# A change to a kernel

A Trainium2 kernel in raw Bass. Each change is traced through the code before it is run; then its result is given, and at the end why.

## The inputs

From the reference program:

~~~python
D_MODEL = 1024
BATCH = 1
SEQ = 256
DEPTH = 2
CHUNK = 64
HEAD_DIM = 64
N_Q_HEADS = D_MODEL // HEAD_DIM
GQA_GROUP = 8
N_KV_HEADS = N_Q_HEADS // GQA_GROUP
WINDOW = 128
WIN_CHUNKS = WINDOW // CHUNK
ROPE_THETA = 10000.0
CONV_CHANNELS = D_MODEL
CONV_WIDTH = 31
D_FF = 2816
FFN_CONV_WIDTH = 3
EPS = 1e-5
NEG_INF = -1e30
ATTN_W = N_Q_HEADS * HEAD_DIM
KV_W = N_KV_HEADS * HEAD_DIM
IN_PROJ = ATTN_W + 2 * KV_W + 2 * CONV_CHANNELS + 2 * D_MODEL
SPLITS = (ATTN_W, ATTN_W + KV_W, ATTN_W + 2 * KV_W, ATTN_W + 2 * KV_W + 2 * CONV_CHANNELS)
kernel_name = 'hybrid_swa_sink_conformer_conv_convffn'
_drawn_inputs = setup_inputs
def setup_inputs(seed: int = 0) -> dict:
    key = jax.random.key(seed)
    ks = jax.random.split(key, 20)
    f32 = jnp.float32
    def nrm(k, shape, scale):
        return jax.random.normal(k, shape, f32) * scale
    x = jax.random.normal(ks[0], (BATCH, SEQ, D_MODEL), f32)
    stream_offset = jax.random.randint(ks[1], (BATCH,), 0, 64, dtype=jnp.int32) * CHUNK
    positions = stream_offset[:, None] + jnp.arange(SEQ, dtype=jnp.int32)[None, :]
    return {
        'x': x,
        'positions': positions,
        'attn_norm_g': 1.0 + nrm(ks[2], (DEPTH, D_MODEL), 0.02),
        'w_in': nrm(ks[3], (DEPTH, D_MODEL, IN_PROJ), D_MODEL ** -0.5),
        'attn_sinks': nrm(ks[4], (DEPTH, N_Q_HEADS), 0.5),
        'w_attn_o': nrm(ks[5], (DEPTH, ATTN_W, D_MODEL), ATTN_W ** -0.5),
        'conv_dw_w': nrm(ks[6], (DEPTH, CONV_WIDTH, CONV_CHANNELS), CONV_WIDTH ** -0.5),
        'conv_dw_b': nrm(ks[7], (DEPTH, CONV_CHANNELS), 0.02),
        'conv_ln_g': 1.0 + nrm(ks[8], (DEPTH, CONV_CHANNELS), 0.02),
        'conv_ln_b': nrm(ks[9], (DEPTH, CONV_CHANNELS), 0.02),
        'w_conv_o': nrm(ks[10], (DEPTH, CONV_CHANNELS, D_MODEL), CONV_CHANNELS ** -0.5),
        'w_out': nrm(ks[11], (DEPTH, D_MODEL, D_MODEL), D_MODEL ** -0.5),
        'ffn_norm_g': 1.0 + nrm(ks[12], (DEPTH, D_MODEL), 0.02),
        'w_ffn_up': nrm(ks[13], (DEPTH, D_MODEL, 2 * D_FF), D_MODEL ** -0.5),
        'ffn_dw_w': nrm(ks[14], (DEPTH, FFN_CONV_WIDTH, 2 * D_FF), FFN_CONV_WIDTH ** -0.5),
        'ffn_dw_b': nrm(ks[15], (DEPTH, 2 * D_FF), 0.02),
        'w_ffn_down': nrm(ks[16], (DEPTH, D_FF, D_MODEL), D_FF ** -0.5),
        'final_norm_g': 1.0 + nrm(ks[17], (D_MODEL,), 0.02),
    }
def setup_inputs(seed=0):
    import zlib
    import numpy as np
    out = dict(_drawn_inputs(seed))
    spreads = {}
    factors = {'attn_norm_g': 4.548,
     'attn_sinks': 8.0,
     'conv_dw_b': 2.673,
     'conv_ln_g': 4.945,
     'conv_ln_b': 5.633,
     'ffn_norm_g': 2.891,
     'ffn_dw_b': 2.8,
     'final_norm_g': 2.871}
    for name, (base, spread) in spreads.items():
        noise = np.random.default_rng([zlib.crc32(name.encode()), seed]).standard_normal(out[name].shape)
        drawn = base * np.exp(spread * noise) if base else spread * noise
        out[name] = __import__('jax').numpy.asarray(drawn.astype(out[name].dtype))
    for name, factor in factors.items():
        out[name] = (out[name] * factor).astype(out[name].dtype)
    return out
~~~

## The kernel

This version passes the check below. Parts that the changes do not touch are left out, as marked.

~~~python
import concourse.bass as bass
from concourse import mybir
from contextlib import ExitStack
DEPTH, D_MODEL, SEQ = 2, 1024, 256
CHUNK, HEAD_DIM, N_HEADS, N_KV = 64, 64, 16, 2
CONV_WIDTH, D_FF = 31, 2816
THETA, EPS = 10000.0, 1e-5
P = 128
NT = D_MODEL // P
T = SEQ
FT = D_FF // P
N_CHUNKS = SEQ // CHUNK
N_PAIRS = N_HEADS // 2
GROUPS = N_CHUNKS * N_KV
GROUP_PAIRS = N_PAIRS // N_KV
BLOCKS = 16
UNIT = BLOCKS * P
RING = 3
U_GLU, U_KV, U_Q, U_GATE = 0, 8, 9, 13
U_AO, U_CO, U_OUT, U_FFN = 21, 25, 29, 33
FFN_STEPS = FT // 2
UNITS = U_FFN + 3 * FFN_STEPS
AHEAD = 2
USES = UNITS // RING
PA_G, PA_CB, PA_LG, PA_LB, PA_FG = 0, 8, 16, 24, 32
PA_CW = 40
PA_SINK = PA_CW + NT * CONV_WIDTH
PA_FW = PA_SINK + N_PAIRS
NPAR = PA_FW + 2 * FT * 4
C_FREQ, C_EPS, C_HALFPI, C_SWAP, C_ID = 0, 1, 2, 4, 132
NCONST = 260
TAPS = CONV_WIDTH
CONV_STEPS = TAPS * NT // 2
ROUNDING = 1.5 * 2.0 ** 23
PI_BELOW = 3.1415925
ANGLE_SCALES = (2 ** 20, 2 ** 10, 1)
TABLE_STEPS = 4 + 5 * len(ANGLE_SCALES)
# ... lines 38 to 40 left out
    for _ in range(2):
# ... lines 42 to 45 left out
def hybrid_encoder(nc, x_in, pos_in, const_in, par_in, gf_in, w_in, y_out):
    f32, f32r, i32 = mybir.dt.float32, mybir.dt.float32r, mybir.dt.int32
    ALU, ACT, AX = mybir.AluOpType, mybir.ActivationFunctionType, mybir.AxisListType
    ctx = ExitStack()
    with ctx:
        def sb(name, shape, dt=f32):
            return ctx.enter_context(nc.sbuf_tensor(name, shape, dt))
        def pb(name):
            return ctx.enter_context(nc.psum_tensor(name, [P, 2, T], f32))
        def sem(name):
            return ctx.enter_context(nc.semaphore(name))
        raw = [sb(f"raw{s}", [P, UNIT]) for s in range(RING)]
        whi = [sb(f"whi{s}", [P, UNIT], f32r) for s in range(RING)]
        wlo = [sb(f"wlo{s}", [P, UNIT], f32r) for s in range(RING)]
        x = sb("x", [P, NT, T])
        hh, hl = sb("hh", [P, NT, T], f32r), sb("hl", [P, NT, T], f32r)
        oh, ol = sb("oh", [P, NT, T], f32r), sb("ol", [P, NT, T], f32r)
        uh, ul = sb("uh", [P, NT, T], f32r), sb("ul", [P, NT, T], f32r)
        fh, fl = oh[:, 0:4, :], ol[:, 0:4, :]
        const = sb("const", [P, NCONST])
        ones = sb("ones", [P, P])
        par_all = sb("par_all", [P, DEPTH * NPAR])
        gf = sb("gf", [P, NT])
# ... lines 69 to 74 left out
        sq = qk[:, 0:2048].rearrange("p (n t) -> p n t", n=NT)
        h32 = qk[:, 2048:4096].rearrange("p (n t) -> p n t", n=NT)
# ... lines 77 to 83 left out
        less_top = sb("less_top", [P, GROUPS, GROUP_PAIRS, 2])
        mass = sb("mass", [P, GROUPS, GROUP_PAIRS, 2])
        whole, share = sb("whole", [P, GROUPS, GROUP_PAIRS]), sb("share", [P, GROUPS, GROUP_PAIRS])
        lnv, rstd, warm = sb("lnv", [P, T]), sb("rstd", [P, T]), sb("warm", [P, 1])
        qraw = [gate[:, 0, 4 + 2 * i:6 + 2 * i, :] for i in range(2)]
        rope_a = gate[:, 1, 4:6, :]
        up = gate[:, 0, 0:4, :].rearrange("p (a n) t -> p a n t", a=2)
        pos_i, turns = probs[0][:, 0:2, :].bitcast(i32), probsT[0][:, 2:4, :]
        ang, aabs = sb("ang", [P, 2, P])[:, :, :], sb("aabs", [P, 2, P])[:, :, :]
        pu = [pb(f"pu{s}") for s in range(RING)]
        ps = [pb(f"ps{i}") for i in range(2)]
        pt, po, pc = pb("pt"), pb("po"), pb("pc")
        down = [ps[0], ps[1], pt, pc]
        swish = [pt, pc]
        outputs = po[:, 0, :].rearrange("p (b t) -> p b t", b=GROUP_PAIRS)
        raw_in = [sem(f"raw_in{s}") for s in range(RING)]
        hi_ready = [sem(f"hi_ready{s}") for s in range(RING)]
        lo_ready = [sem(f"lo_ready{s}") for s in range(RING)]
        unit_done = [sem(f"unit_done{s}") for s in range(RING)]
        x_in_s = [sem(f"x_in{half}") for half in range(2)]
        c_in, pos_s, par_in_s = sem("const_in"), sem("pos_in"), sem("par_in")
        setup, table, act_table = sem("setup"), sem("table"), sem("act_table")
        par_ready, pad_zero = sem("par_ready"), sem("pad_zero")
        sq_ready, stat_done, ln_done, rstd_ready = sem("sq_ready"), sem("stat_done"), sem("ln_done"), sem("rstd_ready")
        h32_ready, hh_ready, hl_ready, x_ready = sem("h32_ready"), sem("hh_ready"), sem("hl_ready"), sem("x_ready")
# ... lines 109 to 113 left out
        xc_ready, t_ready, silu_ready, uh_ready, ul_ready = sem("xc_ready"), sem("t_ready"), sem("silu_ready"), sem("uh_ready"), sem("ul_ready")
# ... lines 115 to 117 left out
        y_ready, y_out_s = sem("y_ready"), sem("y_out")
        def uses(l, u):
            return l * USES + u // RING
        def finished(l, u):
            return uses(l, u) + 1
        def result_read(l, u):
            if u < U_KV:
                return u_ready, l * NT + u + 1
            if u < U_GATE:
# ... lines 127 to 134 left out
        block = ctx.enter_context(nc.Block())
        @block.sync
        def _(sp):
            for half in range(2):
                tiles = slice(NT // 2 * half, NT // 2 * half + NT // 2)
                sp.dma_start(x[:, tiles, :], x_in[:, tiles, :]).then_inc(x_in_s[half], 16)
            def load_unit(s, at):
                sp.dma_start(raw[s][:, :], w_in[at, :, :].rearrange("a p n -> p (a n)")).then_inc(raw_in[s], 16)
            for s in range(RING):
                load_unit(s, slice(s, s + 1))
            for r in range(1, DEPTH * USES):
                for s in range(RING):
                    sp.wait_ge(lo_ready[s], r)
                    load_unit(s, slice(r * RING + s, r * RING + s + 1))
            for half in range(2):
                sp.wait_ge(y_ready, NT // 2 * (half + 1))
                sp.dma_start(y_out[:, 4 * half:4 * half + 4, :], h32[:, 4 * half:4 * half + 4, :]).then_inc(y_out_s, 16)
            sp.wait_ge(y_out_s, 32)
        @block.gpsimd
        def _(pool):
            nc.gpsimd.memset(ones[:, :], 1.0 / D_MODEL).then_inc(setup, 1)
            nc.gpsimd.memset(upad[:, :, 0:CONV_WIDTH - 1], 0.0).then_inc(pad_zero, 1)
            def split_low(s, n):
                pool.wait_ge(hi_ready[s], n + 1)
                nc.gpsimd.tensor_tensor(wlo[s][:, :], raw[s][:, :], whi[s][:, :].bitcast(f32), ALU.subtract).then_inc(lo_ready[s], 1)
            for s in range(AHEAD):
                split_low(s, 0)
            for l in range(DEPTH):
                split_low(2, l * USES)
                for r in range(1, U_FFN // RING):
                    for s in range(RING):
                        split_low(s, l * USES + r)
# ... lines 167 to 171 left out
        @block.scalar
        def _(act):
            A = nc.scalar.activation
            act.dma_start(pos_i, pos_in.partition_broadcast(P)).then_inc(pos_s, 16)
            act.dma_start(const[:, :], const_in).then_inc(c_in, 16)
            act.dma_start(par_all[:, :], par_in).then_inc(par_in_s, 16)
            act.dma_start(gf[:, :], gf_in).then_inc(par_in_s, 16)
            def split_high(l, s, n):
                act.wait_ge(raw_in[s], (l * USES + n + 1) * 16)
                if l * USES + n > 0:
                    act.wait_ge(unit_done[s], l * USES + n)
                A(whi[s][:, :], raw[s][:, :], ACT.Copy).then_inc(hi_ready[s], 1)
            def next_high(l, u):
                if u + RING < UNITS:
                    split_high(l, (u + RING) % RING, (u + RING) // RING)
            def inverse_root(bank, stats, roots, out):
                A(warm[:, :], const[:, C_EPS:C_EPS + 1], ACT.Ln)
                act.wait_ge(stat_done, stats)
                A(lnv[:, :], bank, ACT.Ln, bias=const[:, C_EPS:C_EPS + 1]).then_inc(ln_done, 1)
                act.wait_ge(ln_done, roots)
                A(out, lnv[:, :], ACT.Exp, scale=-0.5).then_inc(rstd_ready, 1)
            def high_pair(high, ready, before, p, src):
                act.wait_ge(h32_ready, before + 2 * p + 2)
                A(high[:, 2 * p:2 * p + 2, :], src, ACT.Copy).then_inc(ready, 1)
            for p in range(NT // 2):
                act.wait_ge(x_in_s[p // 2], 16)
                A(sq[:, 2 * p:2 * p + 2, :], x[:, 2 * p:2 * p + 2, :], ACT.Square).then_inc(sq_ready, 1)
            act.wait_ge(c_in, 16)
            split_high(0, 0, 0)
            inverse_root(po[:, 0, :], 1, 1, po[:, 1, :])
            split_high(0, 1, 0)
            for l in range(DEPTH):
                par = par_all[:, l * NPAR:(l + 1) * NPAR]
                for p in range(NT // 2):
                    high_pair(hh, hh_ready, l * 2 * NT, p, down[p][:, :, :])
                split_high(l, 2, 0)
                for i in range(NT):
                    u = U_GLU + i
                    act.wait_ge(unit_done[u % RING], finished(l, u))
                    if i >= 2:
                        act.wait_ge(u_ready, l * NT + i - 1)
                    A(kvraw[:, i % 2, :], pu[u % RING][:, 1, :], ACT.Tanh, scale=0.5).then_inc(glu_tanh, 1)
                    if i == 2:
                        act.wait_ge(table, TABLE_STEPS)
                        A(sin[:, :], ang, ACT.Sin).then_inc(act_table, 1)
                        A(cos[:, :], aabs, ACT.Sin, scale=-1.0, bias=const[:, C_HALFPI:C_HALFPI + 1]).then_inc(act_table, 1)
# ... lines 218 to 280 left out
                    act.wait_ge(xc_ready, l * 4 + p + 1)
                    A(sq[:, 2 * p:2 * p + 2, :], cv[:, 2 * p:2 * p + 2, :], ACT.Square).then_inc(sq_ready, 1)
                next_high(l, U_AO + 2)
                inverse_root(ps[1][:, 0, :], l * 4 + 3, l * 3 + 2, ps[1][:, 1, :])
                for p in range(NT // 2):
                    act.wait_ge(t_ready, l * 4 + p + 1)
                    if p >= 2:
                        act.wait_ge(ul_ready, l * 8 + p - 1)
                    for t in (2 * p, 2 * p + 1):
                        last = A(swish[p % 2][:, t % 2, :], cv[:, t, :], ACT.Silu, scale=par[:, PA_LG + t:PA_LG + t + 1],
                                 bias=par[:, PA_LB + t:PA_LB + t + 1])
# ... lines 292 to 299 left out
                    A(sq[:, 2 * i:2 * i + 2, :], x[:, 2 * i:2 * i + 2, :], ACT.Square).then_inc(sq_ready, 1)
                    high_pair(uh, uh_ready, l * 2 * NT + NT, i, h32[:, 2 * i:2 * i + 2, :])
                    next_high(l, U_OUT + i)
                inverse_root(po[:, 0, :], l * 4 + 4, l * 3 + 3, rstd[:, :])
                def hidden_tile(k, ab, gcol, vcol, before=None, split=None):
                    act.wait_ge(up_ready, k + 1)
                    if before is not None:
# ... lines 307 to 337 left out
                if l < DEPTH - 1:
                    for s in range(AHEAD):
                        split_high(l, s, USES)
                for i in range(4):
                    act.wait_ge(x_ready, l * 8 + 4 + i + 1)
                    A(sq[:, 2 * i:2 * i + 2, :], x[:, 2 * i:2 * i + 2, :], ACT.Square).then_inc(sq_ready, 1)
                inverse_root(po[:, 0, :], l * 4 + 5, l * 3 + 4, po[:, 1, :])
        @block.vector
        def _(dve):
            V = nc.vector
            V.memset(vwin[CHUNK:P, 0, :], 0.0).then_inc(setup, 1)
            done = [0]
            def step(instruction):
                done[0] += 1
                instruction.then_inc(table, 1)
                dve.wait_ge(table, done[0])
            dve.wait_ge(pos_s, 16)
            dve.wait_ge(c_in, 16)
            step(V.tensor_copy(ang, pos_i))
            step(V.tensor_scalar(ang, ang, const[:, C_FREQ:C_FREQ + 1], None, ALU.mult))
            for scale in ANGLE_SCALES:
                parts = pi_parts(scale)
                step(V.tensor_scalar(turns, ang, 1.0 / sum(parts), ROUNDING, ALU.mult, ALU.add))
                step(V.tensor_scalar(turns, turns, -ROUNDING, None, ALU.add))
                for part in parts:
                    step(V.scalar_tensor_tensor(ang, turns, -part, ang, ALU.mult, ALU.add))
            step(V.tensor_scalar(ang, ang, PI_BELOW, -PI_BELOW, ALU.min, ALU.max))
            step(V.scalar_tensor_tensor(aabs, ang, -1.0, ang, ALU.mult, ALU.max))
            assert done[0] == TABLE_STEPS
            dve.wait_ge(par_in_s, 32)
            def normalise(l, gain, before, roots, hh_before):
                dve.wait_ge(rstd_ready, roots)
                def low(p):
                    dve.wait_ge(hh_ready, hh_before + p + 1)
                    V.tensor_tensor(hl[:, 2 * p:2 * p + 2, :], down[p][:, :, :],
                                    hh[:, 2 * p:2 * p + 2, :].bitcast(f32), ALU.subtract).then_inc(hl_ready, 1)
                for p in range(NT // 2):
                    for t in (2 * p, 2 * p + 1):
                        V.scalar_tensor_tensor(down[p][:, t % 2, :], x[:, t, :], gain[:, t:t + 1], po[:, 1, :],
                                               ALU.mult, ALU.mult).then_inc(h32_ready, 1)
                    if p:
                        low(p - 1)
                low(NT // 2 - 1)
            for l in range(DEPTH):
                par = par_all[:, l * NPAR:(l + 1) * NPAR]
                V.tensor_scalar(par[:, PA_CW:PA_CW + NT * CONV_WIDTH], par[:, PA_CW:PA_CW + NT * CONV_WIDTH], 0.5, None, ALU.mult).then_inc(par_ready, 1)
                for pairs in (top, less_top):
                    for g in range(N_KV):
                        sinks = par[:, PA_SINK + GROUP_PAIRS * g:PA_SINK + GROUP_PAIRS * (g + 1)]
                        V.tensor_copy(pairs[:, N_CHUNKS * g:N_CHUNKS * (g + 1), :, 1],
                                      sinks.unsqueeze(1).to_broadcast([P, N_CHUNKS, GROUP_PAIRS])).then_inc(par_ready, 1)
                normalise(l, par[:, PA_G:PA_G + NT], l * 2 * NT, l * 3 + 1, l * 8)
                dve.wait_ge(pad_zero, 1)
                dve.wait_ge(par_ready, l * 5 + 5)
                def glu(i):
# ... lines 393 to 428 left out
                        rows = slice(64 * odd, 64 * odd + 64)
                        split = [v[rows].rearrange("p n (c t) -> p n c t", c=N_CHUNKS) for v in (a, b)]
                        V.tensor_tensor(outs[odd], split[0], split[1], ALU.add).then_inc(rope_done, 1)
                dve.wait_ge(act_table, l * 2 + 2)
                dve.wait_ge(kv_raw, l + 1)
                rotate(0, pu[U_KV % RING][:, 0:1, :], 1, HEAD_DIM ** -0.5, [kr[:, g:g + 1, :].rearrange("p n (c t) -> p n c t", c=N_CHUNKS) for g in range(N_KV)])
                conv(42, 47)
# ... lines 436 to 495 left out
                for p in range(NT // 2):
                    dve.wait_ge(silu_ready, l * 4 + p + 1)
                    V.tensor_copy(uh[:, 2 * p:2 * p + 2, :], swish[p % 2][:, :, :]).then_inc(uh_ready, 1)
                    dve.wait_ge(uh_ready, l * 8 + p + 1)
                    V.tensor_tensor(ul[:, 2 * p:2 * p + 2, :], swish[p % 2][:, :, :], uh[:, 2 * p:2 * p + 2, :].bitcast(f32),
                                    ALU.subtract).then_inc(ul_ready, 1)
                merge_attention(3)
                dve.wait_ge(ul_ready, l * 8 + 4)
                for bank in down:
                    last = V.memset(bank[:, :, :], 0.0)
                last.then_inc(down_zero, 1)
# ... lines 507 to 515 left out
                    V.scalar_tensor_tensor(hl[:, 2 * i:2 * i + 2, :], y, 0.5, hh[:, 2 * i:2 * i + 2, :].bitcast(f32),
                                           ALU.mult, ALU.subtract).then_inc(hl_ready, 1)
                def split_low(s, n):
                    dve.wait_ge(hi_ready[s], l * USES + n + 1)
                    V.tensor_tensor(wlo[s][:, :], raw[s][:, :], whi[s][:, :].bitcast(f32), ALU.subtract).then_inc(lo_ready[s], 1)
                def input_low(p):
                    dve.wait_ge(uh_ready, l * 8 + 4 + p + 1)
                    V.tensor_tensor(ul[:, 2 * p:2 * p + 2, :], h32[:, 2 * p:2 * p + 2, :],
                                    uh[:, 2 * p:2 * p + 2, :].bitcast(f32), ALU.subtract).then_inc(ul_ready, 1)
                for i in range(4):
# ... lines 526 to 584 left out
                for i in range(4):
                    if i < 3:
                        dve.wait_ge(down_done, l * 3 + i + 1)
                    else:
                        dve.wait_ge(unit_done[2], l * USES + USES)
                    x2 = x[:, 2 * i:2 * i + 2, :]
                    V.tensor_tensor(x2, down[i][:, :, :], x2, ALU.add).then_inc(x_ready, 1)
            dve.wait_ge(rstd_ready, DEPTH * 3 + 1)
            for t in range(NT):
                V.scalar_tensor_tensor(h32[:, t, :], x[:, t, :], gf[:, t:t + 1], po[:, 1, :], ALU.mult, ALU.mult).then_inc(y_ready, 1)
        @block.tensor
        def _(pe):
            MM = nc.tensor.matmul
# ... lines 598 to 600 left out
                MM(out, whi[s][:, w], lo, start=False, stop=False, skip_group_check=accumulate)
                return MM(out, wlo[s][:, w], hi, start=False, stop=stop, skip_group_check=accumulate)
            def unit(s, uses_before, hi, lo, ready=None, between=None):
                pe.wait_ge(hi_ready[s], uses_before + 1)
                pe.wait_ge(lo_ready[s], uses_before + 1)
                for m in range(2):
                    if m == 1 and between is not None:
                        between()
# ... lines 609 to 613 left out
            def sum_pair(bank, src, p, sem, value):
                pe.wait_ge(sem, value)
                for t in (2 * p, 2 * p + 1):
                    last = MM(bank, ones[:, :], src[:, t, :], start=(t == 0), stop=(t == NT - 1), skip_group_check=True)
                if p == NT // 2 - 1:
                    last.then_inc(stat_done, 1)
                return last
            pe.wait_ge(setup, 2)
            for p in range(NT // 2):
                sum_pair(po[:, 0, :], sq, p, sq_ready, p + 1)
            pe.wait_ge(c_in, 16)
            swap, ident = const[:, C_SWAP:C_SWAP + P], const[:, C_ID:C_ID + P]
            for l in range(DEPTH):
                def standard(u, hi, lo, ready=None, between=None):
                    if u >= RING:
                        pe.wait_ge(*result_read(l, u - RING))
                    unit(u % RING, uses(l, u), hi, lo, ready, between)
                def parts_ready(high, high_before, low, low_before):
                    def ready(p):
                        pe.wait_ge(high, high_before + p + 1)
                        pe.wait_ge(low, low_before + p + 1)
                    return ready
# ... lines 636 to 674 left out
                def square_pair(p):
                    sum_pair(ps[1][:, 0, :], sq, p, sq_ready, l * 12 + 4 + p + 1)
                h_ready = parts_ready(hh_ready, l * 8, hl_ready, l * 8)
                for i in range(NT):
                    standard(U_GLU + i, hh, hl, h_ready if i == 0 else None)
                standard(U_KV, hh, hl)
                standard(U_Q, hh, hl)
                pe.wait_ge(kv_raw, l + 1)
# ... lines 683 to 716 left out
                for p in range(NT // 2):
                    square_pair(p)
                standard(U_AO + 3, oh, ol)
                u_parts = parts_ready(uh_ready, l * 8, ul_ready, l * 8)
                for i in range(4):
                    standard(U_CO + i, uh, ul, u_parts if i == 0 else None)
                merged = parts_ready(hh_ready, l * 8 + 4, hl_ready, l * 8 + 4)
                for i in range(4):
                    standard(U_OUT + i, hh, hl, merged if i == 0 else None)
                    if i >= 1:
                        sum_pair(po[:, 0, :], sq, i - 1, sq_ready, l * 12 + 8 + i)
                scaled = parts_ready(uh_ready, l * 8 + 4, ul_ready, l * 8 + 4)
                standard(U_FFN, uh, ul, scaled, lambda: sum_pair(po[:, 0, :], sq, 3, sq_ready, l * 12 + 12))
                pe.wait_ge(down_zero, l + 1)
                standard(U_FFN + 1, uh, ul)
# ... lines 732 to 739 left out
                def ffn_step(j, parity):
                    k = j * 2 + l * FT
                    n = l * USES + j
                    pe.wait_ge(up_ready, k - 1)
                    unit(2, n + 10, uh, ul)
                    pe.wait_ge(up_ready, k)
                    unit(0, n + 11, uh, ul)
                    pe.wait_ge(hi_ready[1], n + 12)
                    pe.wait_ge(lo_ready[1], n + 12)
                    down_unit(1, k - 2, 1 - parity)
                for r in range(FFN_STEPS // 2):
                    ffn_step(r * 2 + 1, 1)
                    ffn_step(r * 2 + 2, 0)
                pe.wait_ge(hi_ready[2], (l + 1) * USES)
                pe.wait_ge(lo_ready[2], (l + 1) * USES)
                pe.wait_ge(fh_ready, (l + 1) * FT)
                pe.wait_ge(fl_ready, (l + 1) * FT)
                for i in range(4):
# ... lines 758 to 763 left out
                        last.then_inc(unit_done[2], 1)
                    if i >= 2:
                        sum_pair(po[:, 0, :], sq, i - 2, sq_ready, l * 12 + 12 + i - 1)
                for p in (2, 3):
                    sum_pair(po[:, 0, :], sq, p, sq_ready, l * 12 + 12 + p + 1)
def kernel(**inputs):
    import numpy as np
    import concourse.bacc as bacc
    from concourse.bass_utils import run_bass_kernel_spmd
    a = {n: np.ascontiguousarray(v) for n, v in inputs.items()}
    def columns(v):
        v = v.reshape(v.shape[:-1] + (v.shape[-1] // P, P))
        return np.moveaxis(v, -1, 0)
# ... lines 777 to 780 left out
        for at, name in ((PA_G, "attn_norm_g"), (PA_CB, "conv_dw_b"), (PA_LG, "conv_ln_g"), (PA_LB, "conv_ln_b"), (PA_FG, "ffn_norm_g")):
# ... lines 782 to 787 left out
        w_in = a["w_in"][l].reshape(NT, P, -1, P)
# ... lines 789 to 797 left out
        down = a["w_ffn_down"][l].reshape(FFN_STEPS, 2, P, D_MODEL)
# ... lines 799 to 809 left out
    const = np.zeros((P, NCONST), np.float32)
    d = np.arange(P)
    const[:, C_FREQ] = THETA ** (-(d % 32) / 32.0)
    const[d ^ 32, C_SWAP + d] = np.where(d % 64 < 32, -1.0, 1.0)
    const[d, C_ID + d] = 1.0
    const[:, C_EPS], const[:, C_HALFPI] = EPS, np.pi / 2
    arrays = {
        "x_t": np.ascontiguousarray(columns(a["x"][0]).transpose(0, 2, 1)),
        "positions": a["positions"].reshape(1, SEQ) if a["positions"].dtype == np.int32 else a["positions"],
        "const": const,
# ... lines 820 to 824 left out
    args = [nc.dram_tensor("in_" + n, v.shape, mybir.dt.from_np(v.dtype), kind="ExternalInput").ap() for n, v in arrays.items()]
    out = nc.dram_tensor("out_y", (P, NT, SEQ), mybir.dt.float32, kind="ExternalOutput").ap()
# ... lines 827 to 831 left out
~~~

## The check

Each version is built for the chip and then run in the instruction-level simulator with its race detector on. The run must end, and the outputs must be finite and agree with the reference within bounds. A version can fail by a data race, a semaphore race, a deadlock, NaN or inf, wrong values, a read of memory that it has not written, or a refusal by the build. The simulator fills memory that was never written with NaN and refuses most reads of bytes that still belong to an earlier tile. The race detector takes semaphore waits and drains, with what follows from them, as order. Queue order serves between TensorE's matmuls and transposes, except in the row-tile case below; on another engine it does not order a compute instruction's write after an earlier compute instruction's read, whatever the distance. It also counts as data races, when nothing orders them, two engines on one PSUM bank and 32-partition quadrant, reads included; two matmuls from different row tiles of one tiling mode into one bank and quadrant; and two Pool instructions in which different Q7 cores both read or both write the same 16 partitions, the cores being counted from each operand's start partition. A wait on an engine's compute instruction covers its earlier compute instructions. Most reads of SBUF or PSUM bytes last written under another tensor's name are refused, padding included.

## Change 1, to the kernel above

~~~diff
--- before.py
+++ after.py
@@ -21,14 +21,16 @@
 FFN_STEPS = FT // 2
 UNITS = U_FFN + 3 * FFN_STEPS
 AHEAD = 2
+PIECES = 4
+PIECE = UNIT // PIECES
 USES = UNITS // RING
 PA_G, PA_CB, PA_LG, PA_LB, PA_FG = 0, 8, 16, 24, 32
 PA_CW = 40
 PA_SINK = PA_CW + NT * CONV_WIDTH
 PA_FW = PA_SINK + N_PAIRS
 NPAR = PA_FW + 2 * FT * 4
-C_FREQ, C_EPS, C_HALFPI, C_SWAP, C_ID = 0, 1, 2, 4, 132
-NCONST = 260
+C_FREQ, C_EPS, C_HALFPI, C_SWAP, C_ID, C_GAIN = 0, 1, 2, 4, 132, 260
+NCONST = 276
 TAPS = CONV_WIDTH
 CONV_STEPS = TAPS * NT // 2
 ROUNDING = 1.5 * 2.0 ** 23
@@ -84,7 +86,7 @@
         less_top = sb("less_top", [P, GROUPS, GROUP_PAIRS, 2])
         mass = sb("mass", [P, GROUPS, GROUP_PAIRS, 2])
         whole, share = sb("whole", [P, GROUPS, GROUP_PAIRS]), sb("share", [P, GROUPS, GROUP_PAIRS])
-        lnv, rstd, warm = sb("lnv", [P, T]), sb("rstd", [P, T]), sb("warm", [P, 1])
+        lnv, rstd = sb("lnv", [P, T]), sb("rstd", [P, T])
         qraw = [gate[:, 0, 4 + 2 * i:6 + 2 * i, :] for i in range(2)]
         rope_a = gate[:, 1, 4:6, :]
         up = gate[:, 0, 0:4, :].rearrange("p (a n) t -> p a n t", a=2)
@@ -100,8 +102,10 @@
         hi_ready = [sem(f"hi_ready{s}") for s in range(RING)]
         lo_ready = [sem(f"lo_ready{s}") for s in range(RING)]
         unit_done = [sem(f"unit_done{s}") for s in range(RING)]
-        x_in_s = [sem(f"x_in{half}") for half in range(2)]
-        c_in, pos_s, par_in_s = sem("const_in"), sem("pos_in"), sem("par_in")
+        x_in_s = [sem(f"x_in{p}") for p in range(NT // 2)]
+        c_in, pos_s, gf_in_s = sem("const_in"), sem("pos_in"), sem("gf_in")
+        par_in_s = [sem(f"par_in{l}") for l in range(DEPTH)]
+        copied, x_kept, glu_scaled = sem("copied"), sem("x_kept"), sem("glu_scaled")
         setup, table, act_table = sem("setup"), sem("table"), sem("act_table")
         par_ready, pad_zero = sem("par_ready"), sem("pad_zero")
         sq_ready, stat_done, ln_done, rstd_ready = sem("sq_ready"), sem("stat_done"), sem("ln_done"), sem("rstd_ready")
@@ -120,6 +124,8 @@
             return l * USES + u // RING
         def finished(l, u):
             return uses(l, u) + 1
+        def split_count(n):
+            return n + PIECES
         def result_read(l, u):
             if u < U_KV:
                 return u_ready, l * NT + u + 1
@@ -135,32 +141,42 @@
         block = ctx.enter_context(nc.Block())
         @block.sync
         def _(sp):
-            for half in range(2):
-                tiles = slice(NT // 2 * half, NT // 2 * half + NT // 2)
-                sp.dma_start(x[:, tiles, :], x_in[:, tiles, :]).then_inc(x_in_s[half], 16)
             def load_unit(s, at):
                 sp.dma_start(raw[s][:, :], w_in[at, :, :].rearrange("a p n -> p (a n)")).then_inc(raw_in[s], 16)
-            for s in range(RING):
-                load_unit(s, slice(s, s + 1))
+            def load_piece(s, p):
+                at = slice(p * PIECE, (p + 1) * PIECE)
+                sp.dma_start(raw[s][:, at], w_in[s:s + 1, :, at].rearrange("a p n -> p (a n)")).then_inc(raw_in[s], 16)
+            for p in range(NT // 2):
+                sp.dma_start(x[:, 2 * p:2 * p + 2, :], x_in[:, 2 * p:2 * p + 2, :]).then_inc(x_in_s[p], 16)
+                load_piece(0, p)
+            for p in range(PIECES):
+                load_piece(1, p)
+            sp.dma_start(par_all[:, 0:NPAR], par_in[:, 0:NPAR]).then_inc(par_in_s[0], 16)
+            for p in range(PIECES):
+                load_piece(2, p)
             for r in range(1, DEPTH * USES):
                 for s in range(RING):
-                    sp.wait_ge(lo_ready[s], r)
+                    sp.wait_ge(lo_ready[s], split_count(r - 1))
                     load_unit(s, slice(r * RING + s, r * RING + s + 1))
-            for half in range(2):
-                sp.wait_ge(y_ready, NT // 2 * (half + 1))
-                sp.dma_start(y_out[:, 4 * half:4 * half + 4, :], h32[:, 4 * half:4 * half + 4, :]).then_inc(y_out_s, 16)
-            sp.wait_ge(y_out_s, 32)
+            for p in range(NT // 2):
+                sp.wait_ge(y_ready, 2 * p + 2)
+                sp.dma_start(y_out[:, 2 * p:2 * p + 2, :], h32[:, 2 * p:2 * p + 2, :]).then_inc(y_out_s, 16)
+            sp.wait_ge(y_out_s, 16 * (NT // 2))
         @block.gpsimd
         def _(pool):
             nc.gpsimd.memset(ones[:, :], 1.0 / D_MODEL).then_inc(setup, 1)
             nc.gpsimd.memset(upad[:, :, 0:CONV_WIDTH - 1], 0.0).then_inc(pad_zero, 1)
             def split_low(s, n):
-                pool.wait_ge(hi_ready[s], n + 1)
+                pool.wait_ge(hi_ready[s], split_count(n))
                 nc.gpsimd.tensor_tensor(wlo[s][:, :], raw[s][:, :], whi[s][:, :].bitcast(f32), ALU.subtract).then_inc(lo_ready[s], 1)
-            for s in range(AHEAD):
-                split_low(s, 0)
+            for s in range(RING):
+                for p in range(PIECES):
+                    at = slice(p * PIECE, (p + 1) * PIECE)
+                    pool.wait_ge(hi_ready[s], p + 1)
+                    nc.gpsimd.tensor_tensor(wlo[s][:, at], raw[s][:, at], whi[s][:, at].bitcast(f32), ALU.subtract).then_inc(lo_ready[s], 1)
             for l in range(DEPTH):
-                split_low(2, l * USES)
+                if l > 0:
+                    split_low(2, l * USES)
                 for r in range(1, U_FFN // RING):
                     for s in range(RING):
                         split_low(s, l * USES + r)
@@ -172,46 +188,66 @@
         @block.scalar
         def _(act):
             A = nc.scalar.activation
+            act.dma_start(const[:, :], const_in).then_inc(c_in, 16)
             act.dma_start(pos_i, pos_in.partition_broadcast(P)).then_inc(pos_s, 16)
-            act.dma_start(const[:, :], const_in).then_inc(c_in, 16)
-            act.dma_start(par_all[:, :], par_in).then_inc(par_in_s, 16)
-            act.dma_start(gf[:, :], gf_in).then_inc(par_in_s, 16)
             def split_high(l, s, n):
-                act.wait_ge(raw_in[s], (l * USES + n + 1) * 16)
-                if l * USES + n > 0:
-                    act.wait_ge(unit_done[s], l * USES + n)
+                act.wait_ge(raw_in[s], split_count(l * USES + n) * 16)
+                act.wait_ge(unit_done[s], l * USES + n)
                 A(whi[s][:, :], raw[s][:, :], ACT.Copy).then_inc(hi_ready[s], 1)
             def next_high(l, u):
                 if u + RING < UNITS:
                     split_high(l, (u + RING) % RING, (u + RING) // RING)
+            def high_piece(s, p):
+                at = slice(p * PIECE, (p + 1) * PIECE)
+                act.wait_ge(raw_in[s], 16 * (p + 1))
+                A(whi[s][:, at], raw[s][:, at], ACT.Copy).then_inc(hi_ready[s], 1)
+            def load_roots():
+                act.preload_act_table_set("natural_log_exp_and_others")
             def inverse_root(bank, stats, roots, out):
-                A(warm[:, :], const[:, C_EPS:C_EPS + 1], ACT.Ln)
                 act.wait_ge(stat_done, stats)
                 A(lnv[:, :], bank, ACT.Ln, bias=const[:, C_EPS:C_EPS + 1]).then_inc(ln_done, 1)
                 act.wait_ge(ln_done, roots)
                 A(out, lnv[:, :], ACT.Exp, scale=-0.5).then_inc(rstd_ready, 1)
+            def gained_high(l, p, src):
+                for t in (2 * p, 2 * p + 1):
+                    gain = const[:, C_GAIN + l * NT + t:C_GAIN + l * NT + t + 1]
+                    last = A(uh[:, t, :], src[:, t % 2, :], ACT.Copy, scale=gain)
+                last.then_inc(uh_ready, 1)
             def high_pair(high, ready, before, p, src):
                 act.wait_ge(h32_ready, before + 2 * p + 2)
                 A(high[:, 2 * p:2 * p + 2, :], src, ACT.Copy).then_inc(ready, 1)
+            load_roots()
+            act.wait_ge(c_in, 16)
             for p in range(NT // 2):
-                act.wait_ge(x_in_s[p // 2], 16)
+                act.wait_ge(x_in_s[p], 16)
+                gained_high(0, p, x[:, 2 * p:2 * p + 2, :])
+                high_piece(0, p)
                 A(sq[:, 2 * p:2 * p + 2, :], x[:, 2 * p:2 * p + 2, :], ACT.Square).then_inc(sq_ready, 1)
-            act.wait_ge(c_in, 16)
-            split_high(0, 0, 0)
-            inverse_root(po[:, 0, :], 1, 1, po[:, 1, :])
-            split_high(0, 1, 0)
+            high_piece(1, 0)
+            inverse_root(po[:, 0, :], 1, 1, rstd[:, :])
+            for p in range(1, PIECES):
+                high_piece(1, p)
+            act.dma_start(par_all[:, NPAR:2 * NPAR], par_in[:, NPAR:2 * NPAR]).then_inc(par_in_s[1], 16)
+            act.dma_start(gf[:, :], gf_in).then_inc(gf_in_s, 16)
             for l in range(DEPTH):
                 par = par_all[:, l * NPAR:(l + 1) * NPAR]
                 for p in range(NT // 2):
                     high_pair(hh, hh_ready, l * 2 * NT, p, down[p][:, :, :])
-                split_high(l, 2, 0)
+                if l == 0:
+                    for p in range(PIECES):
+                        high_piece(2, p)
+                else:
+                    split_high(l, 2, 0)
                 for i in range(NT):
                     u = U_GLU + i
-                    act.wait_ge(unit_done[u % RING], finished(l, u))
+                    if i == 0:
+                        act.wait_ge(glu_scaled, l + 1)
+                    else:
+                        act.wait_ge(unit_done[u % RING], finished(l, u))
                     if i >= 2:
                         act.wait_ge(u_ready, l * NT + i - 1)
                     A(kvraw[:, i % 2, :], pu[u % RING][:, 1, :], ACT.Tanh, scale=0.5).then_inc(glu_tanh, 1)
-                    if i == 2:
+                    if i == NT - 1 and l == 0:
                         act.wait_ge(table, TABLE_STEPS)
                         A(sin[:, :], ang, ACT.Sin).then_inc(act_table, 1)
                         A(cos[:, :], aabs, ACT.Sin, scale=-1.0, bias=const[:, C_HALFPI:C_HALFPI + 1]).then_inc(act_table, 1)
@@ -281,11 +317,12 @@
                     act.wait_ge(xc_ready, l * 4 + p + 1)
                     A(sq[:, 2 * p:2 * p + 2, :], cv[:, 2 * p:2 * p + 2, :], ACT.Square).then_inc(sq_ready, 1)
                 next_high(l, U_AO + 2)
+                load_roots()
                 inverse_root(ps[1][:, 0, :], l * 4 + 3, l * 3 + 2, ps[1][:, 1, :])
                 for p in range(NT // 2):
                     act.wait_ge(t_ready, l * 4 + p + 1)
                     if p >= 2:
-                        act.wait_ge(ul_ready, l * 8 + p - 1)
+                        act.wait_ge(ul_ready, l * 12 + 4 + p - 1)
                     for t in (2 * p, 2 * p + 1):
                         last = A(swish[p % 2][:, t % 2, :], cv[:, t, :], ACT.Silu, scale=par[:, PA_LG + t:PA_LG + t + 1],
                                  bias=par[:, PA_LB + t:PA_LB + t + 1])
@@ -300,6 +337,7 @@
                     A(sq[:, 2 * i:2 * i + 2, :], x[:, 2 * i:2 * i + 2, :], ACT.Square).then_inc(sq_ready, 1)
                     high_pair(uh, uh_ready, l * 2 * NT + NT, i, h32[:, 2 * i:2 * i + 2, :])
                     next_high(l, U_OUT + i)
+                load_roots()
                 inverse_root(po[:, 0, :], l * 4 + 4, l * 3 + 3, rstd[:, :])
                 def hidden_tile(k, ab, gcol, vcol, before=None, split=None):
                     act.wait_ge(up_ready, k + 1)
@@ -338,10 +376,16 @@
                 if l < DEPTH - 1:
                     for s in range(AHEAD):
                         split_high(l, s, USES)
+                load_roots()
                 for i in range(4):
                     act.wait_ge(x_ready, l * 8 + 4 + i + 1)
-                    A(sq[:, 2 * i:2 * i + 2, :], x[:, 2 * i:2 * i + 2, :], ACT.Square).then_inc(sq_ready, 1)
-                inverse_root(po[:, 0, :], l * 4 + 5, l * 3 + 4, po[:, 1, :])
+                    if l < DEPTH - 1:
+                        gained_high(l + 1, i, down[i][:, :, :])
+                    A(sq[:, 2 * i:2 * i + 2, :], down[i][:, :, :], ACT.Square).then_inc(sq_ready, 1)
+                if l < DEPTH - 1:
+                    for i in range(4):
+                        A(x[:, 2 * i:2 * i + 2, :], down[i][:, :, :], ACT.Copy).then_inc(x_kept, 1)
+                inverse_root(po[:, 0, :], l * 4 + 5, l * 3 + 4, rstd[:, :])
         @block.vector
         def _(dve):
             V = nc.vector
@@ -351,42 +395,64 @@
                 done[0] += 1
                 instruction.then_inc(table, 1)
                 dve.wait_ge(table, done[0])
-            dve.wait_ge(pos_s, 16)
-            dve.wait_ge(c_in, 16)
-            step(V.tensor_copy(ang, pos_i))
-            step(V.tensor_scalar(ang, ang, const[:, C_FREQ:C_FREQ + 1], None, ALU.mult))
-            for scale in ANGLE_SCALES:
+            def angle_reduced(scale):
                 parts = pi_parts(scale)
                 step(V.tensor_scalar(turns, ang, 1.0 / sum(parts), ROUNDING, ALU.mult, ALU.add))
                 step(V.tensor_scalar(turns, turns, -ROUNDING, None, ALU.add))
                 for part in parts:
                     step(V.scalar_tensor_tensor(ang, turns, -part, ang, ALU.mult, ALU.add))
-            step(V.tensor_scalar(ang, ang, PI_BELOW, -PI_BELOW, ALU.min, ALU.max))
-            step(V.scalar_tensor_tensor(aabs, ang, -1.0, ang, ALU.mult, ALU.max))
-            assert done[0] == TABLE_STEPS
-            dve.wait_ge(par_in_s, 32)
-            def normalise(l, gain, before, roots, hh_before):
-                dve.wait_ge(rstd_ready, roots)
+            def gained_low(l, p):
+                dve.wait_ge(uh_ready, l * 12 + p + 1)
+                for t in (2 * p, 2 * p + 1):
+                    gain = const[:, C_GAIN + l * NT + t:C_GAIN + l * NT + t + 1]
+                    last = V.scalar_tensor_tensor(ul[:, t, :], down[p][:, t % 2, :], gain, uh[:, t, :].bitcast(f32),
+                                                  ALU.mult, ALU.subtract)
+                last.then_inc(ul_ready, 1)
+            def normalise(l):
+                dve.wait_ge(rstd_ready, l * 3 + 1)
                 def low(p):
-                    dve.wait_ge(hh_ready, hh_before + p + 1)
+                    dve.wait_ge(hh_ready, l * 8 + p + 1)
                     V.tensor_tensor(hl[:, 2 * p:2 * p + 2, :], down[p][:, :, :],
                                     hh[:, 2 * p:2 * p + 2, :].bitcast(f32), ALU.subtract).then_inc(hl_ready, 1)
                 for p in range(NT // 2):
+                    if l > 0:
+                        dve.wait_ge(x_kept, (l - 1) * 4 + p + 1)
                     for t in (2 * p, 2 * p + 1):
-                        V.scalar_tensor_tensor(down[p][:, t % 2, :], x[:, t, :], gain[:, t:t + 1], po[:, 1, :],
+                        gain = const[:, C_GAIN + l * NT + t:C_GAIN + l * NT + t + 1]
+                        V.scalar_tensor_tensor(down[p][:, t % 2, :], down[p][:, t % 2, :], gain, rstd[:, :],
                                                ALU.mult, ALU.mult).then_inc(h32_ready, 1)
                     if p:
                         low(p - 1)
                 low(NT // 2 - 1)
+            dve.wait_ge(c_in, 16)
+            dve.wait_ge(pos_s, 16)
+            step(V.tensor_copy(ang, pos_i))
+            step(V.tensor_scalar(ang, ang, const[:, C_FREQ:C_FREQ + 1], None, ALU.mult))
+            angle_reduced(ANGLE_SCALES[0])
+            for p in range(NT // 2):
+                dve.wait_ge(x_in_s[p], 16)
+                V.tensor_copy(down[p][:, :, :], x[:, 2 * p:2 * p + 2, :]).then_inc(copied, 1)
+                dve.wait_ge(copied, p + 1)
+                gained_low(0, p)
+            angle_reduced(ANGLE_SCALES[1])
             for l in range(DEPTH):
                 par = par_all[:, l * NPAR:(l + 1) * NPAR]
+                normalise(l)
+                dve.wait_ge(unit_done[U_GLU % RING], finished(l, U_GLU))
+                V.tensor_tensor(pu[U_GLU % RING][:, :, :], pu[U_GLU % RING][:, :, :],
+                                rstd[:, :].unsqueeze(1).to_broadcast([P, 2, T]), ALU.mult).then_inc(glu_scaled, 1)
+                dve.wait_ge(par_in_s[l], 16)
                 V.tensor_scalar(par[:, PA_CW:PA_CW + NT * CONV_WIDTH], par[:, PA_CW:PA_CW + NT * CONV_WIDTH], 0.5, None, ALU.mult).then_inc(par_ready, 1)
                 for pairs in (top, less_top):
                     for g in range(N_KV):
                         sinks = par[:, PA_SINK + GROUP_PAIRS * g:PA_SINK + GROUP_PAIRS * (g + 1)]
                         V.tensor_copy(pairs[:, N_CHUNKS * g:N_CHUNKS * (g + 1), :, 1],
                                       sinks.unsqueeze(1).to_broadcast([P, N_CHUNKS, GROUP_PAIRS])).then_inc(par_ready, 1)
-                normalise(l, par[:, PA_G:PA_G + NT], l * 2 * NT, l * 3 + 1, l * 8)
+                if l == 0:
+                    angle_reduced(ANGLE_SCALES[2])
+                    step(V.tensor_scalar(ang, ang, PI_BELOW, -PI_BELOW, ALU.min, ALU.max))
+                    step(V.scalar_tensor_tensor(aabs, ang, -1.0, ang, ALU.mult, ALU.max))
+                    assert done[0] == TABLE_STEPS
                 dve.wait_ge(pad_zero, 1)
                 dve.wait_ge(par_ready, l * 5 + 5)
                 def glu(i):
@@ -429,7 +495,7 @@
                         rows = slice(64 * odd, 64 * odd + 64)
                         split = [v[rows].rearrange("p n (c t) -> p n c t", c=N_CHUNKS) for v in (a, b)]
                         V.tensor_tensor(outs[odd], split[0], split[1], ALU.add).then_inc(rope_done, 1)
-                dve.wait_ge(act_table, l * 2 + 2)
+                dve.wait_ge(act_table, 2)
                 dve.wait_ge(kv_raw, l + 1)
                 rotate(0, pu[U_KV % RING][:, 0:1, :], 1, HEAD_DIM ** -0.5, [kr[:, g:g + 1, :].rearrange("p n (c t) -> p n c t", c=N_CHUNKS) for g in range(N_KV)])
                 conv(42, 47)
@@ -496,11 +562,11 @@
                 for p in range(NT // 2):
                     dve.wait_ge(silu_ready, l * 4 + p + 1)
                     V.tensor_copy(uh[:, 2 * p:2 * p + 2, :], swish[p % 2][:, :, :]).then_inc(uh_ready, 1)
-                    dve.wait_ge(uh_ready, l * 8 + p + 1)
+                    dve.wait_ge(uh_ready, l * 12 + 4 + p + 1)
                     V.tensor_tensor(ul[:, 2 * p:2 * p + 2, :], swish[p % 2][:, :, :], uh[:, 2 * p:2 * p + 2, :].bitcast(f32),
                                     ALU.subtract).then_inc(ul_ready, 1)
                 merge_attention(3)
-                dve.wait_ge(ul_ready, l * 8 + 4)
+                dve.wait_ge(ul_ready, l * 12 + 8)
                 for bank in down:
                     last = V.memset(bank[:, :, :], 0.0)
                 last.then_inc(down_zero, 1)
@@ -516,10 +582,10 @@
                     V.scalar_tensor_tensor(hl[:, 2 * i:2 * i + 2, :], y, 0.5, hh[:, 2 * i:2 * i + 2, :].bitcast(f32),
                                            ALU.mult, ALU.subtract).then_inc(hl_ready, 1)
                 def split_low(s, n):
-                    dve.wait_ge(hi_ready[s], l * USES + n + 1)
+                    dve.wait_ge(hi_ready[s], split_count(l * USES + n))
                     V.tensor_tensor(wlo[s][:, :], raw[s][:, :], whi[s][:, :].bitcast(f32), ALU.subtract).then_inc(lo_ready[s], 1)
                 def input_low(p):
-                    dve.wait_ge(uh_ready, l * 8 + 4 + p + 1)
+                    dve.wait_ge(uh_ready, l * 12 + 8 + p + 1)
                     V.tensor_tensor(ul[:, 2 * p:2 * p + 2, :], h32[:, 2 * p:2 * p + 2, :],
                                     uh[:, 2 * p:2 * p + 2, :].bitcast(f32), ALU.subtract).then_inc(ul_ready, 1)
                 for i in range(4):
@@ -587,11 +653,15 @@
                         dve.wait_ge(down_done, l * 3 + i + 1)
                     else:
                         dve.wait_ge(unit_done[2], l * USES + USES)
-                    x2 = x[:, 2 * i:2 * i + 2, :]
-                    V.tensor_tensor(x2, down[i][:, :, :], x2, ALU.add).then_inc(x_ready, 1)
+                    V.tensor_tensor(down[i][:, :, :], down[i][:, :, :], x[:, 2 * i:2 * i + 2, :], ALU.add).then_inc(x_ready, 1)
+                    if l < DEPTH - 1 and i:
+                        gained_low(l + 1, i - 1)
+                if l < DEPTH - 1:
+                    gained_low(l + 1, 3)
             dve.wait_ge(rstd_ready, DEPTH * 3 + 1)
+            dve.wait_ge(gf_in_s, 16)
             for t in range(NT):
-                V.scalar_tensor_tensor(h32[:, t, :], x[:, t, :], gf[:, t:t + 1], po[:, 1, :], ALU.mult, ALU.mult).then_inc(y_ready, 1)
+                V.scalar_tensor_tensor(h32[:, t, :], down[t // 2][:, t % 2, :], gf[:, t:t + 1], rstd[:, :], ALU.mult, ALU.mult).then_inc(y_ready, 1)
         @block.tensor
         def _(pe):
             MM = nc.tensor.matmul
@@ -601,8 +671,8 @@
                 MM(out, whi[s][:, w], lo, start=False, stop=False, skip_group_check=accumulate)
                 return MM(out, wlo[s][:, w], hi, start=False, stop=stop, skip_group_check=accumulate)
             def unit(s, uses_before, hi, lo, ready=None, between=None):
-                pe.wait_ge(hi_ready[s], uses_before + 1)
-                pe.wait_ge(lo_ready[s], uses_before + 1)
+                pe.wait_ge(hi_ready[s], split_count(uses_before))
+                pe.wait_ge(lo_ready[s], split_count(uses_before))
                 for m in range(2):
                     if m == 1 and between is not None:
                         between()
@@ -619,8 +689,21 @@
                     last.then_inc(stat_done, 1)
                 return last
             pe.wait_ge(setup, 2)
-            for p in range(NT // 2):
-                sum_pair(po[:, 0, :], sq, p, sq_ready, p + 1)
+            def first_unit(l, sums):
+                s = U_GLU % RING
+                for p in range(NT // 2):
+                    pieces = split_count(l * USES) if l else p + 1
+                    pe.wait_ge(hi_ready[s], pieces)
+                    pe.wait_ge(lo_ready[s], pieces)
+                    pe.wait_ge(uh_ready, l * 12 + p + 1)
+                    pe.wait_ge(ul_ready, l * 12 + p + 1)
+                    for k in (2 * p, 2 * p + 1):
+                        for m in range(2):
+                            last = product(pu[s][:, m, :], s, 2 * k + m, uh[:, k, :], ul[:, k, :], k == 0 and m == 0, k == NT - 1, True)
+                    if p == NT // 2 - 1:
+                        last.then_inc(unit_done[s], 1)
+                    for q in sums[p]:
+                        sum_pair(po[:, 0, :], sq, q, sq_ready, l * 12 + q + 1)
             pe.wait_ge(c_in, 16)
             swap, ident = const[:, C_SWAP:C_SWAP + P], const[:, C_ID:C_ID + P]
             for l in range(DEPTH):
@@ -675,8 +758,9 @@
                 def square_pair(p):
                     sum_pair(ps[1][:, 0, :], sq, p, sq_ready, l * 12 + 4 + p + 1)
                 h_ready = parts_ready(hh_ready, l * 8, hl_ready, l * 8)
-                for i in range(NT):
-                    standard(U_GLU + i, hh, hl, h_ready if i == 0 else None)
+                first_unit(l, ((0,), (1,), (2,), (3,)) if l == 0 else ((2,), (3,), (), ()))
+                for i in range(1, NT):
+                    standard(U_GLU + i, hh, hl, h_ready if i == 1 else None)
                 standard(U_KV, hh, hl)
                 standard(U_Q, hh, hl)
                 pe.wait_ge(kv_raw, l + 1)
@@ -717,7 +801,7 @@
                 for p in range(NT // 2):
                     square_pair(p)
                 standard(U_AO + 3, oh, ol)
-                u_parts = parts_ready(uh_ready, l * 8, ul_ready, l * 8)
+                u_parts = parts_ready(uh_ready, l * 12 + 4, ul_ready, l * 12 + 4)
                 for i in range(4):
                     standard(U_CO + i, uh, ul, u_parts if i == 0 else None)
                 merged = parts_ready(hh_ready, l * 8 + 4, hl_ready, l * 8 + 4)
@@ -725,7 +809,7 @@
                     standard(U_OUT + i, hh, hl, merged if i == 0 else None)
                     if i >= 1:
                         sum_pair(po[:, 0, :], sq, i - 1, sq_ready, l * 12 + 8 + i)
-                scaled = parts_ready(uh_ready, l * 8 + 4, ul_ready, l * 8 + 4)
+                scaled = parts_ready(uh_ready, l * 12 + 8, ul_ready, l * 12 + 8)
                 standard(U_FFN, uh, ul, scaled, lambda: sum_pair(po[:, 0, :], sq, 3, sq_ready, l * 12 + 12))
                 pe.wait_ge(down_zero, l + 1)
                 standard(U_FFN + 1, uh, ul)
@@ -744,14 +828,14 @@
                     unit(2, n + 10, uh, ul)
                     pe.wait_ge(up_ready, k)
                     unit(0, n + 11, uh, ul)
-                    pe.wait_ge(hi_ready[1], n + 12)
-                    pe.wait_ge(lo_ready[1], n + 12)
+                    pe.wait_ge(hi_ready[1], split_count(n + 11))
+                    pe.wait_ge(lo_ready[1], split_count(n + 11))
                     down_unit(1, k - 2, 1 - parity)
                 for r in range(FFN_STEPS // 2):
                     ffn_step(r * 2 + 1, 1)
                     ffn_step(r * 2 + 2, 0)
-                pe.wait_ge(hi_ready[2], (l + 1) * USES)
-                pe.wait_ge(lo_ready[2], (l + 1) * USES)
+                pe.wait_ge(hi_ready[2], split_count((l + 1) * USES - 1))
+                pe.wait_ge(lo_ready[2], split_count((l + 1) * USES - 1))
                 pe.wait_ge(fh_ready, (l + 1) * FT)
                 pe.wait_ge(fl_ready, (l + 1) * FT)
                 for i in range(4):
@@ -764,8 +848,9 @@
                         last.then_inc(unit_done[2], 1)
                     if i >= 2:
                         sum_pair(po[:, 0, :], sq, i - 2, sq_ready, l * 12 + 12 + i - 1)
-                for p in (2, 3):
-                    sum_pair(po[:, 0, :], sq, p, sq_ready, l * 12 + 12 + p + 1)
+                if l == DEPTH - 1:
+                    for p in (2, 3):
+                        sum_pair(po[:, 0, :], sq, p, sq_ready, l * 12 + 12 + p + 1)
 def kernel(**inputs):
     import numpy as np
     import concourse.bacc as bacc
@@ -813,6 +898,7 @@
     const[d ^ 32, C_SWAP + d] = np.where(d % 64 < 32, -1.0, 1.0)
     const[d, C_ID + d] = 1.0
     const[:, C_EPS], const[:, C_HALFPI] = EPS, np.pi / 2
+    const[:, C_GAIN:] = columns(a["attn_norm_g"]).reshape(P, -1)
     arrays = {
         "x_t": np.ascontiguousarray(columns(a["x"][0]).transpose(0, 2, 1)),
         "positions": a["positions"].reshape(1, SEQ) if a["positions"].dtype == np.int32 else a["positions"],
~~~

### Trace

**Step 1. The diff, hunk by hunk.**
- Constants: `PIECES = 4`, `PIECE = 2048 // 4 = 512`, `C_GAIN = 260`, `NCONST = 276`.
- `warm` is removed.
- Semaphores: `x_in_s` becomes four, `par_in_s` two, and `gf_in_s`, `copied`, `x_kept`, `glu_scaled` are new. `raw_in` stays one per slot. `split_count(n) = n + 4`.
- sync: x in four DMAs, and the first load of each `raw[s]` in four DMAs on `raw_in[s]`. Output goes in four DMAs.
- gpsimd: first splits by piece on `hi_ready`/`lo_ready`.
- scalar: `high_piece`, `gained_high`, `load_roots`. Sin and cos run in layer 0 only. The layer end reads `down[i]` and copies it to `x`.
- vector: angle steps interleaved, `gained_low`, in-place `normalise`, `glu_scaled`. The residual sum goes to `down[i]`.
- tensor: `first_unit`, the sums moved, counts rebased to `l * 12`.
- host: gains appended to `const`.

**Step 2. Constants and piece geometry.** `C_ID` covers columns 132 to 259 and the gains 260 to 275. Gains of shape (2, 1024) become (128, 2, 8), hence 16 columns. The widths agree. In `first_unit`, p=0 uses blocks 0 to 3 (columns 0 to 511), p=2 uses 8 to 11, and p=3 uses 12 to 15. Each is exactly piece p. The body of `product` is left out, so its slice `w` is not verified here.

**Step 3. Do the first weight pieces arrive under an unambiguous wait?** The SP queue runs `load_piece(0, 0)`, `(0, 1)`, `(0, 2)`, `(0, 3)` with only x DMAs between them and no wait anywhere. All four have `.then_inc(raw_in[s], 16)`. The consumer is `act.wait_ge(raw_in[s], 16 * (p + 1))`, followed at once by `A(whi[s][:, at], raw[s][:, at], ACT.Copy)`.

For s=0, p=0 the wait is 16, while up to 64 increments are outstanding. The Trainium skill's DMA page ("Why a DMA increments its semaphore by 16 and not by 1") says each participating engine posts its own +1 when its share lands. It also says two in-flight DMAs sharing a semaphore can meet a cumulative wait before the earlier DMA has fully landed. Here 12 increments from piece 0 and 4 from piece 1 meet 16 while four engines' shares of piece 0 are absent.

The middle wait of 32 and the wait of 48 have the same form. The last wait of 64 is the full total and is unambiguous. Slots 1 and 2 repeat the pattern.

Does another wait separate the pieces? `x_in_s[p]` is a different DMA's semaphore, and the skill says completion is not FIFO per issuing engine. For p=0, `x_in_s[0]` even precedes the weight piece. Nothing closes this. It is a wait that different increments can meet.

**Step 4. Is the old form any different?** Formerly `raw_in[s]` had one DMA in flight. The next was issued only after `lo_ready[s]`, which follows the read that waited for the full count. Later rounds keep this: r=1 waits `split_count(0) = 4`, after all four pieces are consumed, then adds 16 to 64. `split_high` for n=1 waits (1+4)*16 = 80. Only the first-load pieces have the fault.

**Step 5. Other shared DMA counts.** `par_in_s[0]`, `par_in_s[1]`, `gf_in_s` and each `x_in_s[p]` have one DMA each. `y_out_s` has four, but the only wait is for 64, their total. These close.

**Step 6. Compute counts.** `hi_ready` and `lo_ready` reach 4 after the pieces, then gain 1 per use. `ffn_step` waits `n + 11 + 4`, the old `n + 12` plus three extra. The last wait, `split_count((l + 1) * USES - 1)`, agrees. `uh_ready` gets 4 gained, 4 swish and 4 FFN per layer, so the bases 0, 4 and 8 under `l * 12` agree.

**Step 7. In-place `normalise` against earlier DVE reads of `down`.** In layer 0, stat 1 follows `sum_pair` 3, which comes after the `ul_ready >= 4` wait, so all four `gained_low` reads are complete. In layer 1, sum 3 follows p=1, with `ul_ready >= 14`. This covers reads of `down[0]` and `down[1]`. Before writing `down[2]`, `low(0)` waits `hh_ready >= 9`, whose ACT producer waited for `h32_ready` from a DVE instruction later than `gained_low(1, 3)`. The remaining banks are thereby covered.

**Step 8. Who reads `down[i]` at the layer boundary?** Each `down[i]` is 2*256*4 = 2048 bytes, one bank. For l=0, i=0, ACT waits `x_ready >= 5`. `gained_high` then reads `down[0]` and raises `uh_ready` to 13. Next, ACT's `Square` reads `down[0]` again.

DVE adds into `down[1]`, then `gained_low(1, 0)` waits `uh_ready >= 13` and reads `down[0]`. Does it wait for the Square? The increment sits on the earlier `gained_high`, so it does not. `sq_ready` is not waited on there by DVE. The `ACT.Copy` to `x` also reads these banks, and its `x_kept` is waited on only later in `normalise`.

At i=3 the same holds: `uh_ready` 16 releases DVE, with Square(3) and the x copies still unordered against it. The skill's PSUM page counts ScalarE-read against VectorE-read on one bank and quadrant as a collision, and the check counts it too. This is a second finding, a data race, but at the end of layer 0.

**Step 9. First GLU unit.** PE writes `pu[0]`. DVE waits `unit_done[0]`, scales by `rstd` and raises `glu_scaled`. ACT's i=0 Tanh waits for it. Writer and reader are ordered. The body of `glu` is left out.

**Step 10. Angle tables.** `aabs` is finished before `glu` in layer 0. ACT waits `TABLE_STEPS` at i=7, and DVE waits `act_table >= 2` before `rotate`. The glu steps before `rotate` need the earlier Tanh results, not the tables, as far as printed lines show. Whether `sin` and `cos` survive into layer 1 depends on declarations left out.

**Step 11. Progress in layer 1.** Sums 0 and 1 are issued in the down loop, and sums 2 and 3 in `first_unit`. Sum 2 waits `sq_ready >= 15`. ACT produces this after `x_ready >= 7`, which needs `down_done` 3 and, before it, `uh_ready` 13 from ACT's `gained_high(1, 0)`. No cycle appears in the printed lines.

**Step 12. Weighing.** Two faults stand. The ambiguous `raw_in[s]` waits at 16, 32 and 48 are met at the very start. The unordered ACT and DVE reads of `down[i]` are present on every schedule, but come only at the end of layer 0. The forecast is a semaphore race on `raw_in`. Should same-queue DMA completions be treated as ordered, the PSUM bank race would be the failure instead.

Verdict before the run: it fails with a semaphore race (chance of passing: 6 in 100).

### Result

The version failed with a semaphore race.

~~~text
SemaphoreRace: Activation (I-540) waits for semaphore $100 raw_in0 >= 16, which can be met by SP (I-53) (incremented it to 16) and also by SP (I-59) (incremented it to 64): on hardware the wait may pass after either.
~~~

## Trying a fix

Step 3 found this: I-540 waits for raw_in0 >= 16 while four piece loads, SP I-53 to I-59, may raise it to 64. Each first piece needs its own semaphore. Step 8's bank reads need ACT's Square and copy ordered before gained_low.

~~~diff
--- before.py
+++ after.py
@@ -100,4 +100,5 @@
         outputs = po[:, 0, :].rearrange("p (b t) -> p b t", b=GROUP_PAIRS)
         raw_in = [sem(f"raw_in{s}") for s in range(RING)]
+        piece_in = [[sem(f"piece_in{s}_{p}") for p in range(PIECES)] for s in range(RING)]
         hi_ready = [sem(f"hi_ready{s}") for s in range(RING)]
         lo_ready = [sem(f"lo_ready{s}") for s in range(RING)]
@@ -146,5 +147,5 @@
             def load_piece(s, p):
                 at = slice(p * PIECE, (p + 1) * PIECE)
-                sp.dma_start(raw[s][:, at], w_in[s:s + 1, :, at].rearrange("a p n -> p (a n)")).then_inc(raw_in[s], 16)
+                sp.dma_start(raw[s][:, at], w_in[s:s + 1, :, at].rearrange("a p n -> p (a n)")).then_inc(piece_in[s][p], 16)
             for p in range(NT // 2):
                 sp.dma_start(x[:, 2 * p:2 * p + 2, :], x_in[:, 2 * p:2 * p + 2, :]).then_inc(x_in_s[p], 16)
@@ -192,5 +193,5 @@
             act.dma_start(pos_i, pos_in.partition_broadcast(P)).then_inc(pos_s, 16)
             def split_high(l, s, n):
-                act.wait_ge(raw_in[s], split_count(l * USES + n) * 16)
+                act.wait_ge(raw_in[s], (l * USES + n) * 16)
                 act.wait_ge(unit_done[s], l * USES + n)
                 A(whi[s][:, :], raw[s][:, :], ACT.Copy).then_inc(hi_ready[s], 1)
@@ -200,5 +201,5 @@
             def high_piece(s, p):
                 at = slice(p * PIECE, (p + 1) * PIECE)
-                act.wait_ge(raw_in[s], 16 * (p + 1))
+                act.wait_ge(piece_in[s][p], 16)
                 A(whi[s][:, at], raw[s][:, at], ACT.Copy).then_inc(hi_ready[s], 1)
             def load_roots():
@@ -380,10 +381,8 @@
                 for i in range(4):
                     act.wait_ge(x_ready, l * 8 + 4 + i + 1)
+                    A(sq[:, 2 * i:2 * i + 2, :], down[i][:, :, :], ACT.Square).then_inc(sq_ready, 1)
                     if l < DEPTH - 1:
+                        A(x[:, 2 * i:2 * i + 2, :], down[i][:, :, :], ACT.Copy).then_inc(x_kept, 1)
                         gained_high(l + 1, i, down[i][:, :, :])
-                    A(sq[:, 2 * i:2 * i + 2, :], down[i][:, :, :], ACT.Square).then_inc(sq_ready, 1)
-                if l < DEPTH - 1:
-                    for i in range(4):
-                        A(x[:, 2 * i:2 * i + 2, :], down[i][:, :, :], ACT.Copy).then_inc(x_kept, 1)
                 inverse_root(po[:, 0, :], l * 4 + 5, l * 3 + 4, rstd[:, :])
         @block.vector
~~~

Every piece wait now has one DMA behind it, and raw_in counts only whole units, so use n waits for 16 * n. At the layer boundary uh_ready follows ACT's last read of down[i], so gained_low meets no concurrent reader. Twelve more semaphores are needed. The main remaining risk is in left-out lines, such as whether sin and cos survive into layer 1; the printed orders otherwise close. Chance of passing: 73 in 100.

The patched version passed the check.

The run confirms that the patched version passes; it was not run on a chip. One semaphore per first piece cures the race. The boundary reorder was not tested alone. The first try says the bank reads "need ACT's Square and copy ordered before gained_low"; either order, held by a wait, would do. The copy to `x` now precedes `gained_high`, so it can no longer overlap the read that `gained_low` makes after its wait.

## Why change 1 failed

The rule that decides comes from the Trainium skill's DMA page: each engine that a DMA uses posts its own +1, completion is not FIFO per issuing engine, and a wait for less than the total of the DMAs in flight on one semaphore can be met before the earliest has landed. On a chip `ACT.Copy` could read parts of `raw[0]` that have not landed, giving wrong weights (not run). Before the change each slot's next load waited for `lo_ready[s]`, so at most one DMA on each `raw_in[s]` was in flight.

The trace in hindsight. Step 3 decided it, and step 4 rightly named what protected the old loads.

Step 8's second fault was not reported, since the run stopped earlier (not run). By the printed code it stands: `uh_ready` 13 released `gained_low(1, 0)` while `Square` could still read `down[0]`. The patched version lacks it, because `Square` and the copy to `x` now precede the `gained_high` that raises `uh_ready`.

The result settles step 12's doubt: queue order does not make the cumulative wait safe. Steps 2, 9 and 10 left `product`, `glu` and some declarations open.

To carry over. When one load is cut into several DMAs issued without waits between them, check that every wait for less than all of them is on a semaphore that only the pieces it waits for raise. Below the full total, a cumulative count on one semaphore does not say which piece has landed.
